# A change to a kernel

A Trainium2 kernel in Tile. Each change is traced through the code before it is run; then its result is given, and at the end why.

## The inputs

From the reference program:

~~~python
D_MODEL = 2048
BATCH = 1
SEQ = 1024
DEPTH = 1
DEC_BATCH = 1
DEC_SEQ = 512
PAST_LEN = 128
MIX_WIDTH = D_MODEL
HEAD_DIM = 128
ATTN_WIDTH = MIX_WIDTH // 2
N_HEADS = ATTN_WIDTH // HEAD_DIM
N_KV = 2
GROUP = N_HEADS // N_KV
KV_WIDTH = N_KV * HEAD_DIM
WINDOW = 128
BLOCK = 128
ROPE_THETA = 10000.0
GMLP_WIDTH = MIX_WIDTH - ATTN_WIDTH
GMLP_HEAD_DIM = 128
N_GMLP_HEADS = GMLP_WIDTH // GMLP_HEAD_DIM
CHUNK = 128
PLE_DIM = 256
EPS = 1e-6
IN_SPLITS = (
    ATTN_WIDTH,
    ATTN_WIDTH + KV_WIDTH,
    ATTN_WIDTH + 2 * KV_WIDTH,
    2 * ATTN_WIDTH + 2 * KV_WIDTH,
    2 * ATTN_WIDTH + 2 * KV_WIDTH + GMLP_WIDTH,
    2 * ATTN_WIDTH + 2 * KV_WIDTH + 2 * GMLP_WIDTH,
)
IN_WIDTH = 2 * ATTN_WIDTH + 2 * KV_WIDTH + 3 * GMLP_WIDTH
kernel_name = "hymba_window_gqa_gmlp_sandwich_ple_encoder"
_drawn_inputs = setup_inputs
def setup_inputs(seed: int = 0) -> dict:
    key = jax.random.key(seed)
    ks = jax.random.split(key, 16)
    f = jnp.float32
    nrm = jax.random.normal
    return {
        "x_prompt": nrm(ks[0], (BATCH, SEQ, D_MODEL), f),
        "x_sample": nrm(ks[1], (DEC_BATCH, DEC_SEQ, D_MODEL), f),
        "p_prompt": nrm(ks[2], (DEPTH, BATCH, SEQ, PLE_DIM), f),
        "p_sample": nrm(ks[3], (DEPTH, DEC_BATCH, DEC_SEQ, PLE_DIM), f),
        "pre_norm_g": 1.0 + 0.05 * nrm(ks[4], (DEPTH, D_MODEL), f),
        "w_in": nrm(ks[5], (DEPTH, D_MODEL, IN_WIDTH), f) * D_MODEL ** -0.5,
        "attn_sink": 0.5 * nrm(ks[6], (DEPTH, N_HEADS), f),
        "gmlp_ln_g": 1.0 + 0.05 * nrm(ks[7], (DEPTH, GMLP_WIDTH), f),
        "gmlp_ln_b": 0.02 * nrm(ks[8], (DEPTH, GMLP_WIDTH), f),
        "gmlp_ws": nrm(ks[9], (DEPTH, N_GMLP_HEADS, CHUNK, CHUNK), f) * CHUNK ** -0.5,
        "gmlp_bs": 1.0 + 0.05 * nrm(ks[10], (DEPTH, N_GMLP_HEADS, CHUNK), f),
        "w_out": nrm(ks[11], (DEPTH, MIX_WIDTH, D_MODEL), f) * MIX_WIDTH ** -0.5,
        "post_norm_g": 1.0 + 0.05 * nrm(ks[12], (DEPTH, D_MODEL), f),
        "w_pe": nrm(ks[13], (DEPTH, PLE_DIM, D_MODEL), f) * PLE_DIM ** -0.5,
        "w_pg": nrm(ks[14], (DEPTH, D_MODEL, D_MODEL), f) * D_MODEL ** -0.5,
    }
def setup_inputs(seed=0):
    import zlib
    import numpy as np
    out = dict(_drawn_inputs(seed))
    spreads = {}
    factors = {'attn_sink': 8.0, 'gmlp_ln_b': 6.411}
    for name, (base, spread) in spreads.items():
        noise = np.random.default_rng([zlib.crc32(name.encode()), seed]).standard_normal(out[name].shape)
        drawn = base * np.exp(spread * noise) if base else spread * noise
        out[name] = __import__('jax').numpy.asarray(drawn.astype(out[name].dtype))
    for name, factor in factors.items():
        out[name] = (out[name] * factor).astype(out[name].dtype)
    return out
~~~

## The kernel

This version passes the check below. Parts that the changes do not touch are left out, as marked.

~~~python
import heapq
from contextlib import ExitStack
import concourse.bass as bass
import concourse.tile as tile
from concourse import mybir
from concourse.masks import make_identity
from concourse._compat import with_exitstack
F32 = mybir.dt.float32
F32R = mybir.dt.float32r
AF = mybir.ActivationFunctionType
ALU = mybir.AluOpType
P = 128
D = 2048
KT = D // P
T = 512
NH = 8
EPS = 1e-6
SCALE = float(P) ** -0.5
TOK = 1536
HT = TOK // 2
CH = HT // 2
NB = TOK // P
HB = HT // P
ORDER = (3, 5, 7, 1, 4, 2, 6)
A_OF = {1: (1, (0, 0), (1, 1)), 2: (1, (1, 0), (1, 1)), 3: (0, (0, 0)), 4: (0, (1, 1)),
        5: (1, (0, 0), (0, 1)), 6: (-1, (1, 0), (0, 0)), 7: (-1, (0, 1), (1, 1))}
B_OF = {1: (1, (0, 0), (1, 1)), 2: (0, (0, 0)), 3: (-1, (0, 1), (1, 1)), 4: (-1, (1, 0), (0, 0)),
        5: (0, (1, 1)), 6: (1, (0, 0), (0, 1)), 7: (1, (1, 0), (1, 1))}
class Line:
    def __init__(self):
        self.now = 0.0
        self.jobs = []
# ... lines 33 to 49 stand in the diff
        while self.jobs and self.jobs[0][0] <= self.now:
            self._step()
# ... lines 52 to 59 stand in the diff
    nc = tc.nc
    const = ctx.enter_context(tc.tile_pool(name="const", bufs=1))
    ap_ = ctx.enter_context(tc.tile_pool(name="ap", bufs=8))
    arp = ctx.enter_context(tc.tile_pool(name="arp", bufs=8))
    wtp = ctx.enter_context(tc.tile_pool(name="wtp", bufs=3))
    wrp = ctx.enter_context(tc.tile_pool(name="wrp", bufs=4))
    cp = ctx.enter_context(tc.tile_pool(name="cp", bufs=16))
    wk = ctx.enter_context(tc.tile_pool(name="wk", bufs=6))
    s4p = ctx.enter_context(tc.tile_pool(name="s4p", bufs=5))
    pp = ctx.enter_context(tc.tile_pool(name="pp", bufs=4))
    small = ctx.enter_context(tc.tile_pool(name="small", bufs=2))
# ... lines 71 to 77 stand in the diff
    def four(name, shape=None, dt=F32):
        return s4p.tile(shape or [P, 1024], dt, tag="s4", name=name)
    def banks(name):
        return psm.tile([P, 2, T], F32, tag="ps", name=name)
    def side(name):
        return pss.tile([P, T], F32, tag="sd", name=name)
    def scratch(name, shape):
        return dram.tile(shape, F32, tag=name, name=name)
    def load(dst, src):
        nc.sync.dma_start(out=dst, in_=src)
    store = load
    ident = const.tile([P, P], F32, tag="ident", name="ident")
    make_identity(nc, ident)
    ones = const.tile([P, P], F32, tag="ones", name="ones")
    nc.vector.memset(ones, 1.0)
    nhalf = const.tile([P, HB], F32, tag="nhalf", name="nhalf")
    nc.vector.memset(nhalf, -0.5)
    def add(eng, o, a, b):
        eng.tensor_tensor(out=o, in0=a, in1=b, op=ALU.add)
    def sub(eng, o, a, b):
        eng.tensor_tensor(out=o, in0=a, in1=b, op=ALU.subtract)
# ... lines 99 to 106 stand in the diff
    def mm3(ps, l, r, start, stop, us):
        nc.tensor.matmul(ps, lhsT=l[0], rhs=r[0], start=start, stop=False)
        nc.tensor.matmul(ps, lhsT=l[0], rhs=r[1], start=False, stop=False)
        nc.tensor.matmul(ps, lhsT=l[1], rhs=r[0], start=False, stop=stop)
        line.spend(3 * us)
    def cols(c, n):
        return [("c", c + i) for i in range(n)]
    def grps(c, n, off=0):
        return [("g", c, off + i * P) for i in range(n)]
    w_k, w_v = grps(0, 2), grps(0, 2, 256)
    w_ga = cols(4, 4) + cols(12, 4)
    w_q = cols(8, 4) + cols(16, 4)
    w_u = cols(20, 4) + cols(36, 4)
    w_vg = grps(24, 4) + grps(28, 4)
    w_gg = cols(32, 4) + cols(40, 4)
    w_y = grps(44, 4) + cols(48, 12)
    w_pg = grps(62, 4) + cols(66, 12)
    C_PE = 60
    def load_w(dst, f, h):
        if f[0] == "c":
            load(dst, wall[f[1], :, h * 1024:(h + 1) * 1024])
            return
        for i in range(2):
            src = wall[f[1] + 2 * h + i].rearrange("p (k n) -> p k n", k=4)
            load(dst[:, i * 512:(i + 1) * 512].rearrange("p (k n) -> p k n", k=4),
                 src[:, :, f[2]:f[2] + P])
    class Sweep:
        def __init__(self, name, a, pairs, leave):
# ... lines 135 to 141 stand in the diff
        for kh, n in quarters:
# ... lines 143 to 171 stand in the diff
        if pr == 3:
            sw.u[i] = cp.tile([P, HT], F32, tag="c", name=f"u{nm}")
            nc.scalar.activation(halves(sw.u[i]), p, AF.Copy)
            return
        if pr == 5:
            sw.v[i] = cp.tile([P, HT], F32, tag="c", name=f"v{nm}")
        u, v = halves(sw.u[i]), halves(sw.v[i])
        if pr == 7:
            sub(V, v, p, v)
            return
        if pr == 1:
            add(V, v, v, p)
# ... lines 184 to 192 stand in the diff
            add(V, v, v, p)
            sub(V, u, u, p)
# ... lines 195 to 260 stand in the diff
    mask_sb = const.tile([P, 3 * P], F32, tag="mask", name="mask_sb")
    lng = const.tile([P, NH], F32, tag="lng", name="lng")
    lnb = const.tile([P, NH], F32, tag="lnb", name="lnb")
    tab = {}
# ... lines 265 to 307 stand in the diff
    vg_d = [scratch(f"vg{h}", [HB, P, 1024]) for h in range(2)]
    gu_d = [[scratch(f"gu{i}_{h}", [P, HT]) for h in range(2)] for i in range(8)]
    gum_d = [[scratch(f"gum{i}_{h}", [P, HT]) for h in range(2)] for i in range(8)]
    at_d = [[scratch(f"at{g}_{h}", [4, P, HT]) for h in range(2)] for g in range(2)]
    m1 = [[scratch(f"ma{i}_{h}", [P, HT]) for h in range(2)] for i in range(8)]
# ... lines 313 to 321 stand in the diff
        for s, e, p in segs:
            c, sn = tab["cos"][:, p:p + e - s], tab["sin"][:, p:p + e - s]
# ... lines 324 to 333 stand in the diff
            for j in range(3):
                s = c * CH + j * P
# ... lines 336 to 391 stand in the diff
        h, off = n // HB, (n % HB) * P
        r = [work(f"aq{nm}"), work(f"ak{nm}")]
# ... lines 394 to 492 stand in the diff
                V.scalar_tensor_tensor(out=tab["bt"][:, s], in0=ps[:, i * P:(i + 1) * P],
                                       scalar=lnb[:, hd:hd + 1], in1=b[:, s], op0=ALU.mult, op1=ALU.add)
    def mixing(h, c):
# ... lines 496 to 503 stand in the diff
            for hf in range(2):
# ... lines 505 to 544 stand in the diff
    tvg, tu = tagged(w_vg, "vg"), tagged(w_u, "u")
    tga, tgg = tagged(w_ga, "ga"), tagged(w_gg, "gg")
    ty, tpg = tagged(w_y, "y"), tagged(w_pg, "pg")
    vgu = list(zip(tvg, tu))
    m_ = [m1, m2]
# ... lines 550 to 655 stand in the diff
    return w.reshape(KT, P, n, P).transpose(2, 1, 0, 3).reshape(n, P, KT * P)
def _groups(w):
    n = w.shape[1] // T
    return w.reshape(4, 4, P, n, T).transpose(3, 0, 2, 1, 4).reshape(4 * n, P, 4 * T)
def kernel(**inputs):
    import numpy as np
    import concourse.bacc as _bacc
    from concourse.bass_utils import run_bass_kernel_spmd as _run
    a = {k: np.asarray(v) for k, v in inputs.items()}
    xT = np.ascontiguousarray(np.concatenate([a["x_prompt"][0], a["x_sample"][0]], 0).T)
    pT = np.ascontiguousarray(np.concatenate([a["p_prompt"][0, 0], a["p_sample"][0, 0]], 0).T)
    w_in, w_out, w_pe, w_pg = a["w_in"][0], a["w_out"][0], a["w_pe"][0], a["w_pg"][0]
    q, ga = _columns(w_in[:, 0:1024]), _columns(w_in[:, 1536:2560])
    u, gg = _columns(w_in[:, 2560:3584]), _columns(w_in[:, 4608:5632])
    parts = [_groups(w_in[:, 1024:1536]), ga[0:4], q[0:4], ga[4:8], q[4:8], u[0:4],
             _groups(w_in[:, 3584:4608]), gg[0:4], u[4:8], gg[4:8]]
    parts += [_groups(w_out[:, 0:512]), _columns(w_out[:, 512:])]
    parts.append(w_pe.reshape(2, P, 2, 8, P).transpose(2, 1, 3, 0, 4).reshape(2, P, 2048))
    parts += [_groups(w_pg[:, 0:512]), _columns(w_pg[:, 512:])]
    wall = np.ascontiguousarray(np.concatenate(parts, 0))
    e = np.arange(0, P, 2, dtype=np.float32) / np.float32(P)
    inv = (np.float32(1.0) / (10000.0 ** e.astype(np.float64)).astype(np.float32)).astype(np.float32)
# ... lines 678 to 684 left out
    arrays = {
        "xT": xT, "pT": pT, "wall": wall,
        "pre_g": cn(a["pre_norm_g"][0].reshape(KT, P).T),
        "post_g": cn(a["post_norm_g"][0].reshape(KT, P).T),
# ... lines 689 to 696 left out
    args = [nc.dram_tensor(n, v.shape, F32, kind="ExternalInput").ap() for n, v in arrays.items()]
    args.append(nc.dram_tensor("outT", (D, 3 * T), F32, kind="ExternalOutput").ap())
# ... lines 699 to 703 left out
~~~

## The check

Each version is built for the chip and then run in the instruction-level simulator with its race detector on. The run must end, and the outputs must be finite and agree with the reference within bounds. A version can fail by a data race, a semaphore race, a deadlock, NaN or inf, wrong values, a read of memory that it has not written, or a refusal by the build. The simulator fills memory that was never written with NaN and refuses most reads of bytes that still belong to an earlier tile. Tile gives a tile its slot at its first write; tiles of one tag take their slots in the order in which the code first writes them, while other ready work may be reordered; a deadlock over slots is found when the kernel is built.

## Change 1, to the kernel above

~~~diff
--- before.py
+++ after.py
@@ -33,17 +33,15 @@
         self.count = 0
     def spawn(self, gen, after=0.0):
         self.count += 1
-        job = [gen, False]
-        heapq.heappush(self.jobs, (self.now + after, self.count, job))
-        return job
+        heapq.heappush(self.jobs, (self.now + after, self.count, gen))
     def _step(self):
-        due, c, job = heapq.heappop(self.jobs)
+        due, c, gen = heapq.heappop(self.jobs)
         self.now = max(self.now, due)
         try:
-            wait = next(job[0])
-            heapq.heappush(self.jobs, (self.now + wait, c, job))
+            wait = next(gen)
+            heapq.heappush(self.jobs, (max(self.now, due) + wait, c, gen))
         except StopIteration:
-            job[1] = True
+            pass
     def spend(self, us):
         self.now += us
     def run_due(self):
@@ -52,8 +50,11 @@
     def until(self, done):
         while not done():
             self._step()
-    def finish(self, job):
-        self.until(lambda: job[1])
+def lazy(make):
+    yield from make()
+def when(done):
+    while not done():
+        yield 0.5
 @with_exitstack
 def tile_encoder_layer(ctx: ExitStack, tc: tile.TileContext, xT, pT, wall, pre_g, post_g, sink,
                        ln_g, ln_b, wsT, bs, cos, sin, mask, out):
@@ -71,7 +72,8 @@
     psm = ctx.enter_context(tc.tile_pool(name="psm", bufs=2, space=bass.MemoryType.PSUM))
     pss = ctx.enter_context(tc.tile_pool(name="pss", bufs=4, space=bass.MemoryType.PSUM))
     dram = ctx.enter_context(tc.tile_pool(name="dram", bufs=1, space=bass.MemoryType.DRAM))
-    ctx.enter_context(tc.manual_schedule(engines={mybir.EngineType.PE}))
+    E = mybir.EngineType
+    ctx.enter_context(tc.manual_schedule(engines={E.PE, E.DVE, E.Activation, E.Pool, E.SP}))
     line = Line()
     def work(name):
         return wk.tile([P, HT], F32, tag="wk", name=name)
@@ -99,8 +101,9 @@
     def mul(eng, o, a, b):
         eng.tensor_tensor(out=o, in0=a, in1=b, op=ALU.mult)
     V, G = nc.vector, nc.gpsimd
-    def split_to(src, hi, lo):
+    def split_to(src, hi, lo, us=1.2):
         nc.scalar.activation(hi, src, AF.Copy)
+        yield us
         sub(V, lo, src, hi.bitcast(F32))
     def halves(t):
         return t.rearrange("p (c x) -> p c x", c=2)
@@ -135,7 +138,8 @@
             self.name, self.a, self.pairs, self.leave = name, a, pairs, leave
             n = len(pairs)
             self.u, self.v = [None] * n, [None] * n
-    def make_weights(sw, pr, i):
+    weights, raw, operands = {}, {}, {}
+    def make_weights(j, sw, pr, i):
         nm = f"{sw.name}{pr}_{i}"
         sign, *quarters = B_OF[pr]
         rs = []
@@ -143,29 +147,30 @@
             r = wrp.tile([P, 1024], F32, tag="wr", name=f"wr{nm}_{n}{kh}")
             load_w(r, sw.pairs[i][n][0], kh)
             rs.append(r)
+        yield 9.0
         if sign:
             (add if sign > 0 else sub)(G, rs[0], rs[0], rs[1])
+            yield 3.5
         w = wtp.tile([P, 2, 1024], F32R, tag="wt", name=f"wt{nm}")
-        split_to(rs[0], w[:, 0, :], w[:, 1, :])
-        return w
-    def fetch_operand(sw, pr, k):
+        yield from split_to(rs[0], w[:, 0, :], w[:, 1, :])
+        weights[j] = w
+    def fetch_operand(s, sw, pr, k):
         nm = f"{sw.name}{pr}_{k}"
         sign, *quarters = A_OF[pr]
         rs = []
         for pool, tag, (th, kh) in zip((arp, wk), ("ar", "wk"), quarters):
-            src = sw.a[th][kh][k]
-            if src[0] == "sb":
-                return src[1]
             r = pool.tile([P, HT], F32, tag=tag, name=f"ar{nm}_{th}{kh}")
-            load(r, src[1])
+            load(r, sw.a[th][kh][k])
             rs.append(r)
         if sign:
+            yield 9.0
             (add if sign > 0 else sub)(V, rs[0], rs[0], rs[1])
-        return rs[0]
-    def split_operand(sw, pr, k, r):
+        raw[s, k] = rs[0]
+    def split_operand(s, sw, pr, k):
+        yield from when(lambda: (s, k) in raw)
         a = ap_.tile([P, 2, HT], F32R, tag="a", name=f"a{sw.name}{pr}_{k}")
-        split_to(r, a[:, 0, :], a[:, 1, :])
-        return a
+        yield from split_to(raw.pop((s, k)), a[:, 0, :], a[:, 1, :], 1.0)
+        operands[s, k] = a
     def leave_product(sw, pr, i, ps):
         nm = f"{sw.name}_{i}"
         p = ps[:, :, 0:CH]
@@ -184,9 +189,13 @@
             add(V, u, u, p)
             return
         n, h = {5: (1, 0), 4: (0, 0), 2: (0, 1), 6: (1, 1)}[pr]
-        if pr in (5, 4):
+        if pr == 5:
+            nc.scalar.activation(v, p, AF.Copy)
             o = work(f"o{nm}_{pr}")
-            add(V, halves(o), u if pr == 5 else v, p)
+            add(V, halves(o), u, p)
+        elif pr == 4:
+            o = work(f"o{nm}_{pr}")
+            add(V, halves(o), v, p)
             nc.scalar.activation(v, p, AF.Copy)
         elif pr == 2:
             o = sw.v[i]
@@ -195,66 +204,70 @@
         else:
             o = sw.u[i]
             add(V, u, u, p)
-        sw.leave(sw.pairs[i][n], h, o)
-    def rstd_rows(acc, name):
+        yield 1.3
+        yield from sw.leave(sw.pairs[i][n], h, o)
+    def norm_job(acc, name, into):
         ps = side(f"ss_{name}")
         for t in range(HB):
             nc.tensor.matmul(ps[:, t:t + 1], lhsT=acc[:, t * P:(t + 1) * P], rhs=ones[:, 0:1],
                              start=True, stop=True)
         line.spend(0.5)
+        yield 0.8
         col = small.tile([P, HB], F32, tag="rstd", name=f"rstd_{name}")
         V.tensor_scalar(out=col, in0=ps[:, 0:HB], scalar1=1.0 / D, scalar2=EPS,
                         op0=ALU.mult, op1=ALU.add)
+        yield 0.4
         G.tensor_tensor(out=col, in0=col, in1=nhalf, op=ALU.pow)
+        yield 2.0
         dg = work(f"dg_{name}")
         V.tensor_tensor(out=dg.rearrange("p (t q) -> p t q", t=HB),
                         in0=ident.unsqueeze(1).broadcast_to([P, HB, P]),
                         in1=col.unsqueeze(2).broadcast_to([P, HB, P]), op=ALU.mult)
-        return dg
-    def rstd_bcast(dg, name):
+        yield 2.0
         rb = four(f"rb_{name}")
         for c in range(2):
             ps = side(f"rb_{name}{c}")
             nc.tensor.matmul(ps[:, 0:CH], lhsT=ones, rhs=dg[:, c * CH:(c + 1) * CH], start=True, stop=True)
             line.spend(0.65)
             nc.scalar.activation(rb[:, c * CH:(c + 1) * CH], ps[:, 0:CH], AF.Copy)
-        return rb
-    def norm_job(acc, name, into):
-        yield 0.1
-        dg = rstd_rows(acc, name)
-        yield 4.0
-        into.append(rstd_bcast(dg, name))
-    def accumulate(acc, first, x, name, eng):
+        yield 0.8
+        into.append(rb)
+    def accumulate(acc, first, x, sq, eng):
         if first:
             nc.scalar.activation(acc[:, 0:HT], x, AF.Square)
             return
-        sq = work(f"sq{name}")
         nc.scalar.activation(sq, x, AF.Square)
+        yield 1.2
         add(eng, acc[:, 0:HT], acc[:, 0:HT], sq)
     pre_sb = const.tile([P, KT], F32, tag="pre", name="pre_sb")
+    pq, wpe, x0, x_acc, x_rb, x_sum = {}, {}, {}, [], [], [0, 0]
     def pe_operand(k, h):
         r = arp.tile([P, HT], F32, tag="ar", name=f"pr{k}_{h}")
         load(r, pT[k * P:(k + 1) * P, h * HT:(h + 1) * HT])
+        yield 5.0
         a = ap_.tile([P, 2, HT], F32R, tag="a", name=f"pa{k}_{h}")
-        split_to(r, a[:, 0, :], a[:, 1, :])
-        return a
+        yield from split_to(r, a[:, 0, :], a[:, 1, :], 1.0)
+        pq[k, h] = a
     def pe_weights(i):
         r = wrp.tile([P, 1024], F32, tag="wr", name=f"wrpe{i}")
         load(r, wall[C_PE + i // 2, :, (i % 2) * 1024:(i % 2 + 1) * 1024])
+        yield 4.5
         w = wtp.tile([P, 2, 1024], F32R, tag="wt", name=f"wtpe{i}")
-        split_to(r, w[:, 0, :], w[:, 1, :])
-        return w
-    wpe = [pe_weights(0)]
-    pq = [[pe_operand(k, h) for k in range(2)] for h in range(2)]
-    wpe += [pe_weights(1), pe_weights(2)]
-    load(pre_sb, pre_g)
-    x0, x_acc, x_rb = [], [], []
-    x_acc.append(four("accx0"))
-    for k in range(KT):
+        yield from split_to(r, w[:, 0, :], w[:, 1, :])
+        wpe[i] = w
+    def x0_tile(k):
         t = cp.tile([P, HT], F32, tag="c", name=f"x0_{k}")
         load(t, xT[k * P:(k + 1) * P, 0:HT])
-        x0.append(t)
-        accumulate(x_acc[0], k == 0, t, f"x0_{k}", G)
+        x0[k] = t
+        yield 7.0 + 0.6 * k
+        if k == 0:
+            x_acc.append(four("accx0"))
+        yield from accumulate(x_acc[0], k == 0, t, None if k == 0 else work(f"sq{k}"), G)
+        x_sum[0] += 1
+    def after(done, *gens):
+        yield from when(done)
+        for g in gens:
+            line.spawn(g)
     post_sb = const.tile([P, KT], F32, tag="post", name="post_sb")
     sink_sb = const.tile([P, NH], F32, tag="sink", name="sink_sb")
     nsink = const.tile([P, NH], F32, tag="nsink", name="nsink")
@@ -265,43 +278,74 @@
     def load_late():
         load(post_sb, post_g)
         load(sink_sb, sink.partition_broadcast(P))
-        V.tensor_scalar(out=nsink, in0=sink_sb, scalar1=-1.0, scalar2=None, op0=ALU.mult)
         load(mask_sb, mask)
         for t, src in ((lng, ln_g), (lnb, ln_b)):
             load(t, src.rearrange("o (h p) -> p (o h)", p=P))
-    def load_angles():
         for nm, src in (("cos", cos), ("sin", sin)):
             tab[nm] = four(nm)
             load(tab[nm], src)
+        yield 9.0
+        V.tensor_scalar(out=nsink, in0=sink_sb, scalar1=-1.0, scalar2=None, op0=ALU.mult)
     pe_d = [[scratch(f"pe{j}_{h}", [P, HT]) for h in range(2)] for j in range(KT)]
-    nj = None
-    for j in range(16):
-        if j == 6:
-            wpe.append(pe_weights(3))
-        if j == 11:
-            nj = line.spawn(norm_job(x_acc[0], "x0", x_rb))
-        w = wpe[j // 4]
-        for h in range(2):
-            ps = banks(f"pspe{j}_{h}")
-            for k in range(2):
-                a = (j % 4) * 256 + k * P
-                for c in range(2):
-                    mm3(ps[:, c, 0:CH], [w[:, s, a:a + P] for s in range(2)],
-                        [pq[h][k][:, s, c * CH:(c + 1) * CH] for s in range(2)], k == 0, k == 1, 0.1733)
-            line.run_due()
-            o = work(f"pe{j}_{h}")
-            V.tensor_copy(out=halves(o), in_=ps[:, :, 0:CH])
-            store(pe_d[j][h], o)
-    line.finish(nj)
-    load_late()
+    def leave_pe(j, h, ps):
+        o = arp.tile([P, HT], F32, tag="ar", name=f"pe{j}_{h}")
+        V.tensor_copy(out=halves(o), in_=ps[:, :, 0:CH])
+        yield 1.6
+        store(pe_d[j][h], o)
+    line.spawn(pe_weights(0))
+    for k in range(2):
+        line.spawn(pe_operand(k, 0))
+    for k in range(2):
+        line.spawn(pe_operand(k, 1), 0.1)
+    line.spawn(pe_weights(1), 0.2)
+    line.run_due()
+    line.spend(0.3)
+    line.run_due()
+    load(pre_sb, pre_g)
+    for k in range(KT):
+        line.spawn(x0_tile(k), 0.1)
+    line.spawn(after(lambda: x_sum[0] == KT, lazy(lambda: norm_job(x_acc[0], "x0", x_rb))), 20.0)
+    def embed():
+        for j in range(16):
+            line.until(lambda: j // 4 in wpe)
+            if j in (1, 6):
+                line.spawn(pe_weights(2 + j // 4))
+            if j == 8:
+                line.spawn(load_late())
+            if j == 12:
+                line.spawn(make_weights(1, *items[1]))
+            w = wpe[j // 4]
+            for h in range(2):
+                line.until(lambda: (0, h) in pq and (1, h) in pq)
+                ps = banks(f"pspe{j}_{h}")
+                for k in range(2):
+                    a = (j % 4) * 256 + k * P
+                    for c in range(2):
+                        mm3(ps[:, c, 0:CH], [w[:, s, a:a + P] for s in range(2)],
+                            [pq[k, h][:, s, c * CH:(c + 1) * CH] for s in range(2)], k == 0, k == 1, 0.1733)
+                    line.run_due()
+                line.spawn(leave_pe(j, h, ps), 0.1)
     hn = [[[scratch(f"h{t}{q}_{k}", [P, HT]) for k in range(8)] for q in range(2)] for t in range(2)]
     def normed(t, k, rb):
         V.scalar_tensor_tensor(out=t, in0=t, scalar=pre_sb[:, k:k + 1], in1=rb[:, 0:HT],
                                op0=ALU.mult, op1=ALU.mult)
     def quarters(tile_of):
-        return [[[("d", tile_of(8 * q + k, t)) for k in range(8)] for q in range(2)] for t in range(2)]
+        return [[[tile_of(8 * q + k, t) for k in range(8)] for q in range(2)] for t in range(2)]
     a_x = quarters(lambda k, t: hn[t][k // 8][k % 8])
-    a_x0 = [[list(q) for q in t] for t in a_x]
+    embedded = []
+    def first_operand(k):
+        if k >= 4:
+            yield from when(lambda: embedded)
+        raw[0, k] = x0[k]
+        yield from split_operand(0, sweeps[0], 3, k)
+    def x0_normed():
+        yield from when(lambda: x_rb)
+        for k in range(KT):
+            normed(x0[k], k, x_rb[0])
+            if k < 8:
+                line.spawn(first_operand(k), 1.3)
+            yield 2.2
+            store(hn[0][k // 8][k % 8], x0[k])
     q_d = [[scratch(f"q{g}_{h}", [4, P, HT]) for h in range(2)] for g in range(2)]
     k_d = [scratch(f"k{g}", [P, TOK]) for g in range(2)]
     v_d = [scratch(f"v{g}", [NB, P, P]) for g in range(2)]
@@ -313,9 +357,9 @@
     m2 = [[scratch(f"mm{i}_{h}", [P, HT]) for h in range(2)] for i in range(8)]
     y_d = [[scratch(f"y{k}_{h}", [P, HT]) for h in range(2)] for k in range(KT)]
     x2_d = [[scratch(f"x2{k}_{h}", [P, HT]) for h in range(2)] for k in range(KT)]
-    pending = []
-    y_acc, y_rb = [None, None], [[], []]
+    y_acc, y_rb, y_sum = [None, None], [[], []], [0, 0]
     attended, mixed = set(), set()
+    vg_left, qkv_left = [0, 0], [0]
     def rope(o, h, dst, name):
         b = work(f"rb{name}")
         segs = ((0, HT, 0),) if h == 0 else ((0, 256, HT), (256, HT, 0))
@@ -324,10 +368,12 @@
             mul(V, b[0:64, s:e], o[64:128, s:e], sn[64:128])
             mul(V, b[64:128, s:e], o[0:64, s:e], sn[0:64])
             mul(G, o[:, s:e], o[:, s:e], c)
+        yield 4.5
         add(G, o, o, b)
+        yield 3.0
         store(dst, o)
-    def turned(o, name, dst):
-        yield 8.0
+        qkv_left[0] += 1
+    def turned(o, name, dst, left, i):
         t = work(f"tn{name}")
         for c in range(2):
             ps = side(f"tn{name}{c}")
@@ -336,56 +382,70 @@
                 nc.tensor.transpose(ps[:, j * P:(j + 1) * P], o[:, s:s + P], ident)
             line.spend(0.33)
             nc.scalar.activation(t[:, c * CH:(c + 1) * CH], ps[:, 0:CH], AF.Copy)
+        yield 2.5
         store(dst, t.rearrange("p (t d) -> p t d", t=HB))
+        left[i] += 1
+    come = {}
+    def prepare(f, h):
+        kind, i = f[1], f[2]
+        nm = f"{kind}{i}_{h}"
+        if kind == "ga":
+            line.until(lambda: all((i // 4, n) in attended for n in range(h * HB, (h + 1) * HB)))
+            t = come[kind, i, h] = work(f"at{nm}")
+            load(t, at_d[i // 4][h][i % 4])
+        elif kind == "gg":
+            line.until(lambda: all((h, c) in mixed for c in range(2)))
+            t = come[kind, i, h] = work(f"gm{nm}")
+            load(t, gum_d[i][h])
+        elif kind == "pg":
+            t, x = come[kind, i, h] = work(f"lp{nm}"), four(f"lx{nm}")
+            load(t, pe_d[i][h])
+            load(x[:, 0:HT], x2_d[i][h])
     def leave(f, h, o):
         kind, i = f[1], f[2]
         nm = f"{kind}{i}_{h}"
         if kind == "q":
-            rope(o, h, q_d[i // 4][h][i % 4], nm)
+            yield from rope(o, h, q_d[i // 4][h][i % 4], nm)
         elif kind == "k":
-            rope(o, h, k_d[i][:, h * HT:(h + 1) * HT], nm)
+            yield from rope(o, h, k_d[i][:, h * HT:(h + 1) * HT], nm)
         elif kind == "v":
-            pending.append(line.spawn(turned(o, nm, v_d[i][h * HB:(h + 1) * HB].rearrange("t p d -> p t d"))))
+            yield 3.0
+            yield from turned(o, nm, v_d[i][h * HB:(h + 1) * HB].rearrange("t p d -> p t d"), qkv_left, 0)
         elif kind == "vg":
             nc.scalar.activation(o, o, AF.Gelu)
-            pending.append(line.spawn(turned(
-                o, nm, vg_d[h][:, :, i * P:(i + 1) * P].rearrange("t p d -> p t d")), 1.5))
+            yield 5.0
+            yield from turned(o, nm, vg_d[h][:, :, i * P:(i + 1) * P].rearrange("t p d -> p t d"), vg_left, h)
         elif kind == "u":
             nc.scalar.activation(o, o, AF.Gelu)
+            yield 1.8
             store(gu_d[i][h], o)
-        elif kind == "ga":
-            line.until(lambda: all((i // 4, n) in attended for n in range(h * HB, (h + 1) * HB)))
-            t = work(f"at{nm}")
-            load(t, at_d[i // 4][h][i % 4])
+        elif kind in ("ga", "gg"):
             nc.scalar.activation(o, o, AF.Silu)
-            mul(V, o, o, t)
-            store(m1[i][h], o)
-        elif kind == "gg":
-            line.until(lambda: all((h, c) in mixed for c in range(2)))
-            t = work(f"gm{nm}")
-            load(t, gum_d[i][h])
-            nc.scalar.activation(o, o, AF.Silu)
-            mul(V, o, o, t)
-            store(m2[i][h], o)
+            yield 1.2
+            mul(V, o, o, come.pop((kind, i, h)))
+            yield 1.8
+            store((m1 if kind == "ga" else m2)[i][h], o)
         elif kind == "y":
             if y_acc[h] is None:
                 y_acc[h] = four(f"accy{h}")
-                accumulate(y_acc[h], True, o, nm, V)
+                yield from accumulate(y_acc[h], True, o, None, V)
             else:
-                accumulate(y_acc[h], False, o, nm, V)
+                yield from accumulate(y_acc[h], False, o, work(f"sqy{nm}"), V)
+            y_sum[h] += 1
             store(y_d[i][h], o)
         elif kind == "pg":
-            t, x = work(f"lp{nm}"), work(f"lx{nm}")
-            load(t, pe_d[i][h])
-            load(x, x2_d[i][h])
+            t, x = come.pop((kind, i, h))
             nc.scalar.activation(o, o, AF.Sigmoid)
+            yield 1.2
             mul(V, o, o, t)
-            add(G, o, o, x)
+            yield 1.5
+            add(G, o, o, x[:, 0:HT])
+            yield 3.0
             store(out[i * P:(i + 1) * P, h * HT:(h + 1) * HT], o)
     def span_of(n):
         lo, hi = (0, 8) if n < 8 else (8, 12)
         return max(lo, n - 1), min(hi, n + 2)
-    def attend_qk(g, n):
+    def attend_qk(g, n, into):
         b0, b1 = span_of(n)
         w = (b1 - b0) * P
         nm = f"{g}_{n}"
@@ -394,99 +454,124 @@
         load(r[0][:, 0:512].rearrange("p (i t) -> p i t", i=4),
              q_d[g][h][:, :, off:off + P].rearrange("i p t -> p i t"))
         load(r[1][:, 0:w], k_d[g][:, b0 * P:b1 * P])
+        yield 9.0
         q = four(f"qs{nm}", [P, 2, 512], F32R)
         ks = four(f"ks{nm}", [P, 2, 512], F32R)
-        split_to(r[0][:, 0:512], q[:, 0, :], q[:, 1, :])
-        split_to(r[1][:, 0:w], ks[:, 0, 0:w], ks[:, 1, 0:w])
-        return q, ks
-    def attend_v(g, n):
+        nc.scalar.activation(q[:, 0, :], r[0][:, 0:512], AF.Copy)
+        nc.scalar.activation(ks[:, 0, 0:w], r[1][:, 0:w], AF.Copy)
+        yield 0.8
+        sub(V, q[:, 1, :], r[0][:, 0:512], q[:, 0, :].bitcast(F32))
+        yield 0.6
+        sub(V, ks[:, 1, 0:w], r[1][:, 0:w], ks[:, 0, 0:w].bitcast(F32))
+        yield 1.2
+        into.append((q, ks))
+    def attend_v(g, n, into):
         b0, b1 = span_of(n)
         w = (b1 - b0) * P
         nm = f"{g}_{n}"
         r = work(f"av{nm}")
         load(r[:, 0:w].rearrange("p (b d) -> p b d", b=b1 - b0), v_d[g][b0:b1].rearrange("b p d -> p b d"))
+        yield 9.0
         vs = four(f"vs{nm}", [P, 2, 512], F32R)
-        split_to(r[:, 0:w], vs[:, 0, 0:w], vs[:, 1, 0:w])
-        return vs
-    def attend(g, n, q, ks, nxt):
+        yield from split_to(r[:, 0:w], vs[:, 0, 0:w], vs[:, 1, 0:w], 0.8)
+        yield 0.8
+        into.append(vs)
+    def attend(g, n, got):
         b0, b1 = span_of(n)
         m0 = (b0 - n + 1) * P
         nb = b1 - b0
         w = nb * P
         nm = f"{g}_{n}"
         h, off = n // HB, (n % HB) * P
+        yield from when(lambda: got)
+        q, ks = got.pop()
         mx = small.tile([P, 4], F32, tag="mx", name=f"mx{nm}")
         sm = small.tile([P, 4], F32, tag="sm", name=f"sm{nm}")
         es = small.tile([P, 4], F32, tag="es", name=f"es{nm}")
-        vs = attend_v(g, n)
-        ps_ = []
-        for i in range(4):
+        gv = []
+        line.spawn(attend_v(g, n, gv), 1.0)
+        ss, ps_ = [], []
+        def reduce(i):
             hd = 4 * g + i
-            s = side(f"s{nm}_{i}")
-            mm3(s[:, 0:w], [q[:, x, i * P:(i + 1) * P] for x in range(2)],
-                [ks[:, x, 0:w] for x in range(2)], True, True, w / 2400. + 0.0133)
             p = pp.tile([P, 3 * P], F32, tag="p", name=f"p{nm}_{i}")
-            V.tensor_tensor_reduce(out=p[:, 0:w], in0=s[:, 0:w], in1=mask_sb[:, m0:m0 + w],
+            V.tensor_tensor_reduce(out=p[:, 0:w], in0=ss[i][:, 0:w], in1=mask_sb[:, m0:m0 + w],
                                    op0=ALU.add, op1=ALU.min, scale=-SCALE,
                                    scalar=nsink[:, hd:hd + 1], accum_out=mx[:, i:i + 1])
-            nc.scalar.activation(p[:, 0:w], p[:, 0:w], AF.Exp, scale=-1.0, bias=mx[:, i:i + 1],
+            ps_.append(p)
+        def expo(i):
+            nc.scalar.activation(ps_[i][:, 0:w], ps_[i][:, 0:w], AF.Exp, scale=-1.0, bias=mx[:, i:i + 1],
                                  accum_out=sm[:, i:i + 1])
-            ps_.append(p)
-            yield 0.8
+        for i in range(6):
+            if i < 4:
+                ss.append(side(f"s{nm}_{i}"))
+                mm3(ss[i][:, 0:w], [q[:, x, i * P:(i + 1) * P] for x in range(2)],
+                    [ks[:, x, 0:w] for x in range(2)], True, True, w / 2400. + 0.0133)
+            if 1 <= i < 5:
+                reduce(i - 1)
+            if i >= 2:
+                expo(i - 2)
+            yield 1.0
         add(V, es, mx, sink_sb[:, 4 * g:4 * g + 4])
+        yield 0.3
         nc.scalar.activation(es, es, AF.Exp)
+        yield 0.6
         add(V, sm, sm, es)
         V.reciprocal(out=sm, in_=sm)
+        yield 0.6
         for i in range(4):
             nc.scalar.activation(ps_[i][:, 0:w], ps_[i][:, 0:w], AF.Copy, scale=sm[:, i:i + 1])
-        if nxt is not None:
-            nxt()
-        yield 12.0
-        pts = []
+        yield 4.0
+        pts = {}
         def turn(b):
             tp = side(f"t{nm}_{b}")
             for i in range(4):
                 nc.tensor.transpose(tp[:, i * P:(i + 1) * P], ps_[i][:, b * P:(b + 1) * P], ident)
             line.spend(0.43)
-            pt = four(f"pt{nm}_{b}", [P, 2, 512], F32R)
-            split_to(tp, pt[:, 0, :], pt[:, 1, :])
-            pts.append(pt)
+            yield 0.4
+            pt = pts[b] = four(f"pt{nm}_{b}", [P, 2, 512], F32R)
+            yield from split_to(tp, pt[:, 0, :], pt[:, 1, :], 0.9)
         def weigh(b):
             mm3(o, [vs[:, x, b * P:(b + 1) * P] for x in range(2)],
                 [pts[b][:, x, :] for x in range(2)], b == 0, b == nb - 1, 0.2266)
-        turn(0)
-        yield 1.0
-        turn(1)
-        yield 5.0
+        yield from turn(0)
+        yield from turn(1)
+        yield from when(lambda: gv)
+        vs = gv[0]
+        yield 2.0
         o = side(f"o{nm}")
         weigh(0)
         if nb > 2:
-            turn(2)
-        yield 4.0
+            yield from turn(2)
+            yield 2.0
         for b in range(1, nb):
             weigh(b)
+        yield 0.8
         t = work(f"ao{nm}")
         nc.scalar.activation(t[:, 0:512], o, AF.Copy)
+        yield 1.5
         store(at_d[g][h][:, :, off:off + P].rearrange("i p t -> p i t"),
               t[:, 0:512].rearrange("p (i t) -> p i t", i=4))
         attended.add((g, n))
     def attention(h):
         jobs = [(g, n) for n in range(h * HB, (h + 1) * HB) for g in range(2)]
-        got = [attend_qk(*jobs[0])]
-        yield 9.0
+        got = [[] for _ in jobs]
+        line.spawn(attend_qk(*jobs[0], got[0]))
+        yield 12.0
         for i, jb in enumerate(jobs):
-            nxt = (lambda: got.append(attend_qk(*jobs[i + 1]))) if i + 1 < len(jobs) else None
-            yield from attend(*jb, *got.pop(0), nxt)
+            if i + 1 < len(jobs):
+                line.spawn(attend_qk(*jobs[i + 1], got[i + 1]), 10.0)
+            yield from attend(*jb, got[i])
     def mix_tables():
         tab["ws"], tab["bt"] = four("ws"), four("bt")
         load(tab["ws"], wsT)
         b = four("bs_b")
         load(b, bs.partition_broadcast(P))
-        yield 4.0
+        yield 9.0
         for j in range(2):
             ps = side(f"wsum{j}")
             nc.tensor.matmul(ps, lhsT=ones, rhs=tab["ws"][:, j * 512:(j + 1) * 512], start=True, stop=True)
             line.spend(0.87)
+            yield 1.0
             for i in range(4):
                 hd = 4 * j + i
                 s = slice(hd * P, (hd + 1) * P)
@@ -496,8 +581,11 @@
         vn = []
         for t in range(3):
             z = four(f"vn{h}{c}{t}")
+            load(z, vg_d[h][3 * c + t])
+            vn.append(z)
+        yield 9.0
+        for t, z in enumerate(vn):
             nm = f"{h}{c}{t}"
-            load(z, vg_d[h][3 * c + t])
             sb = small.tile([P, 2, 6], F32, tag="st", name=f"st{nm}")
             mv = small.tile([P, 2], F32, tag="mv", name=f"mv{nm}")
             rv = small.tile([P, 1], F32, tag="rv", name=f"rv{nm}")
@@ -505,40 +593,47 @@
                 V.bn_stats(out=sb[:, hf, :], in_=z[:, hf * 512:(hf + 1) * 512])
             V.bn_aggr(out=mv, in_=sb)
             V.tensor_scalar(out=rv, in0=mv[:, 1:2], scalar1=EPS, scalar2=None, op0=ALU.add)
+            yield 2.0
             G.tensor_tensor(out=rv, in0=rv, in1=nhalf[:, 0:1], op=ALU.pow)
+            yield 3.0
             V.tensor_scalar(out=z, in0=z, scalar1=mv[:, 0:1], scalar2=rv[:, 0:1],
                             op0=ALU.subtract, op1=ALU.mult)
-            vn.append(z)
+        yield 3.0
+        for hd in range(8):
+            line.spawn(mix_head(h, c, hd, vn))
             yield 3.0
-        yield 8.0
-        for hd in range(8):
-            s = slice(hd * P, (hd + 1) * P)
-            ps = side(f"mx{h}{c}{hd}")
-            for t in range(3):
-                nc.tensor.matmul(ps[:, t * P:(t + 1) * P], lhsT=vn[t][:, s], rhs=tab["ws"][:, s],
-                                 start=True, stop=True)
-            line.spend(0.66)
-            m = work(f"mx{h}{c}{hd}")
-            load(m[:, CH:HT], gu_d[hd][h][:, c * CH:(c + 1) * CH])
-            V.scalar_tensor_tensor(out=m[:, 0:CH].rearrange("p (t q) -> p t q", t=3),
-                                   in0=ps[:, 0:CH].rearrange("p (t q) -> p t q", t=3),
-                                   scalar=lng[:, hd:hd + 1],
-                                   in1=tab["bt"][:, s].unsqueeze(1).broadcast_to([P, 3, P]),
-                                   op0=ALU.mult, op1=ALU.add)
-            mul(G, m[:, 0:CH], m[:, 0:CH], m[:, CH:HT])
-            store(gum_d[hd][h][:, c * CH:(c + 1) * CH], m[:, 0:CH])
-            yield 2.5
+        yield from when(lambda: mix_count.get((h, c)) == 8)
         mixed.add((h, c))
+    mix_count = {}
+    def mix_head(h, c, hd, vn):
+        s = slice(hd * P, (hd + 1) * P)
+        m = work(f"mx{h}{c}{hd}")
+        load(m[:, CH:HT], gu_d[hd][h][:, c * CH:(c + 1) * CH])
+        ps = side(f"mx{h}{c}{hd}")
+        for t in range(3):
+            nc.tensor.matmul(ps[:, t * P:(t + 1) * P], lhsT=vn[t][:, s], rhs=tab["ws"][:, s],
+                             start=True, stop=True)
+        line.spend(0.66)
+        yield 0.5
+        V.scalar_tensor_tensor(out=m[:, 0:CH].rearrange("p (t q) -> p t q", t=3),
+                               in0=ps[:, 0:CH].rearrange("p (t q) -> p t q", t=3),
+                               scalar=lng[:, hd:hd + 1],
+                               in1=tab["bt"][:, s].unsqueeze(1).broadcast_to([P, 3, P]),
+                               op0=ALU.mult, op1=ALU.add)
+        yield 7.0
+        mul(V, m[:, 0:CH], m[:, 0:CH], m[:, CH:HT])
+        yield 1.5
+        store(gum_d[hd][h][:, c * CH:(c + 1) * CH], m[:, 0:CH])
+        mix_count[h, c] = mix_count.get((h, c), 0) + 1
     def small_jobs():
+        yield from when(lambda: qkv_left[0] == 24)
         yield from attention(0)
         yield from mix_tables()
         for h in range(2):
-            while not all(left[f"vg{h}"]):
-                yield 2.0
+            yield from when(lambda: vg_left[h] == 8)
             for c in range(2):
                 yield from mixing(h, c)
         yield from attention(1)
-    left = {"vg0": [False], "vg1": [False]}
     def tagged(ws, kind):
         return [(w, kind, i) for i, w in enumerate(ws)]
     tk, tv, tq = tagged(w_k, "k"), tagged(w_v, "v"), tagged(w_q, "q")
@@ -550,106 +645,111 @@
     a_y = quarters(lambda k, t: m_[k // 8][k % 8][t])
     a_p = quarters(lambda k, t: x2_d[k][t])
     sweeps = [
-        Sweep("a", a_x0, [tuple(tk), tuple(tv)] + [tuple(tq[2 * i:2 * i + 2]) for i in range(4)] + vgu[0:2], leave),
+        Sweep("a", a_x, [tuple(tk), tuple(tv)] + [tuple(tq[2 * i:2 * i + 2]) for i in range(4)] + vgu[0:2], leave),
         Sweep("b", a_x, vgu[2:8], leave),
         Sweep("c", a_x, list(zip(tgg, tga)), leave),
         Sweep("y", a_y, [(ty[i], ty[i + 8]) for i in range(8)], leave),
         Sweep("p", a_p, [(tpg[i], tpg[i + 8]) for i in range(8)], leave),
     ]
     todo = {}
-    def along(name, pr, i, fn):
-        todo.setdefault((name, pr, i), []).append(fn)
+    def along(name, pr, i, gen, after=0.0):
+        todo.setdefault((name, pr, i), []).append((gen, after))
     def x1_squares(k):
         t = work(f"x1_{k}")
+        load(t, xT[k * P:(k + 1) * P, HT:TOK])
+        yield 9.0
         if k == 0:
             x_acc.append(four("accx1"))
+        yield from accumulate(x_acc[1], k == 0, t, t, G)
+        x_sum[1] += 1
+        if x_sum[1] == KT:
+            line.spawn(norm_job(x_acc[1], "x1", x_rb), 2.5)
+    def x1_normed(k):
+        t = work(f"xb{k}") if k < 12 else cp.tile([P, HT], F32, tag="c", name=f"xb{k}")
         load(t, xT[k * P:(k + 1) * P, HT:TOK])
-        accumulate(x_acc[1], k == 0, t, f"x1_{k}", G)
-    def x1_normed(k):
-        line.until(lambda: len(x_rb) > 1)
-        t = work(f"xb{k}")
-        load(t, xT[k * P:(k + 1) * P, HT:TOK])
+        if k >= 8:
+            r = arp.tile([P, HT], F32, tag="ar", name=f"ara7_{k - 8}")
+            load(r, a_x[0][1][k - 8])
+        yield 9.0
+        yield from when(lambda: len(x_rb) > 1)
         normed(t, k, x_rb[1])
+        yield 1.4
+        if k >= 8:
+            sub(V, r, r, t)
+            raw[2, k - 8] = r
         store(hn[1][k // 8][k % 8], t)
     for k in range(KT):
-        along("a", 3, k // 2, lambda k=k: x1_squares(k))
-    along("a", 5, 0, load_angles)
-    along("a", 5, 0, lambda: pending.append(line.spawn(norm_job(x_acc[1], "x1", x_rb), 4.0)))
+        along("a", 3, k // 2, x1_squares(k), 4.0 * (k % 2))
     for k in range(8):
-        along("a", 5, 2 + k // 2, lambda k=k: x1_normed(8 + k))
-        along("a", 7, k, lambda k=k: x1_normed(k))
-    def x2_tile(k, h):
-        line.until(lambda: y_rb[h])
-        y, x = work(f"y{k}_{h}"), work(f"x{k}_{h}")
-        load(y, y_d[k][h])
+        along("a", 5, 2 + (k + 4) % 8 // 2, x1_normed(8 + k), 4.0 * (k % 2))
+        along("a", 1, k, x1_normed(k))
+    def x2_tile(k, h, direct=None):
+        y = four(f"y{k}_{h}")
+        x = work(f"x{k}_{h}") if direct is None else arp.tile([P, HT], F32, tag="ar", name=f"x{k}_{h}")
+        load(y[:, 0:HT], y_d[k][h])
         load(x, xT[k * P:(k + 1) * P, h * HT:(h + 1) * HT])
-        V.scalar_tensor_tensor(out=y, in0=y, scalar=post_sb[:, k:k + 1], in1=y_rb[h][0][:, 0:HT],
-                               op0=ALU.mult, op1=ALU.mult)
-        add(G, x, x, y)
+        yield 9.0
+        yield from when(lambda: y_rb[h])
+        V.scalar_tensor_tensor(out=y[:, 0:HT], in0=y[:, 0:HT], scalar=post_sb[:, k:k + 1],
+                               in1=y_rb[h][0][:, 0:HT], op0=ALU.mult, op1=ALU.mult)
+        yield 2.0
+        add(V, x, x, y[:, 0:HT])
+        if direct is not None:
+            raw[direct, k] = x
+        yield 1.8
         store(x2_d[k][h], x)
-    along("y", 2, 0, lambda: pending.append(line.spawn(norm_job(y_acc[0], "y0", y_rb[0]), 9.0)))
-    along("p", 3, 0, lambda: pending.append(line.spawn(norm_job(y_acc[1], "y1", y_rb[1]), 9.0)))
+    S_P = 4 * len(ORDER)
+    for h in range(2):
+        name = ("y", 2, 0) if h == 0 else ("p", 3, 0)
+        along(*name, after(lambda h=h: y_sum[h] == KT, lazy(lambda h=h: norm_job(y_acc[h], f"y{h}", y_rb[h]))), 1.0)
     for k in range(8):
-        along("y", 2, 2 + k * 6 // 8, lambda k=k: x2_tile(k, 0))
-        along("y", 6, k, lambda k=k: x2_tile(8 + k, 0))
-        along("p", 3, 2 + k * 6 // 8, lambda k=k: x2_tile(8 + k, 1))
-        along("p", 5, k, lambda k=k: x2_tile(k, 1))
+        along("y", 2, 1 + k * 7 // 8, x2_tile(8 + k, 0), 2.0)
+        along("y", 6, k, x2_tile(k, 0, S_P))
+        along("p", 3, 1 + k * 7 // 8, x2_tile(8 + k, 1), 2.0)
+        along("p", 1, k, x2_tile(k, 1))
     segs = [(sw, pr) for sw in sweeps for pr in ORDER]
     items = [(sw, pr, i) for sw, pr in segs for i in range(len(sw.pairs))]
-    weights, raw, operands = {}, {}, {}
-    def ahead(j):
-        if j < len(items):
-            sw, pr, i = items[j]
-            weights[j] = make_weights(sw, pr, i)
-    def fetch(s, ks):
-        if s < len(segs):
-            raw.setdefault(s, []).extend(fetch_operand(*segs[s], k) for k in ks)
-    def split(s):
-        if s < len(segs):
-            operands[s] = [split_operand(*segs[s], k, r) for k, r in enumerate(raw.pop(s))]
-    ahead(0)
-    for k in range(8):
-        normed(x0[k], k, x_rb[0])
-        store(hn[0][0][k], x0[k])
-        a_x0[0][0][k] = ("sb", x0[k])
-        if k == 1:
-            ahead(1)
-    fetch(0, range(8))
-    split(0)
-    for k in range(8):
-        a_x0[0][0][k] = a_x[0][0][k]
-        normed(x0[k + 8], k + 8, x_rb[0])
-        store(hn[0][1][k], x0[k + 8])
+    made_along = {(0, k) for k in range(8)} | {(2, k) for k in range(8)} | {(S_P, k) for k in range(8)}
+    line.spawn(make_weights(0, *items[0]), 34.0)
+    line.spawn(x0_normed(), 25.0)
+    embed()
+    pq.clear()
+    embedded.append(True)
+    line.spawn(make_weights(2, *items[2]))
     j = 0
     for s, (sw, pr) in enumerate(segs):
         n = len(sw.pairs)
+        out_of = {5: (1, 0), 4: (0, 0), 2: (0, 1), 6: (1, 1)}.get(pr)
         for i in range(n):
-            ahead(j + 2)
-            for fn in todo.get((sw.name, pr, i), ()):
-                fn()
-            fetch(s + 1, [k for k in range(8) if n - 6 + k // 2 == i])
-            if i == n - 1:
-                split(s + 1)
-            w, a = weights.pop(j), operands[s]
+            if j + 3 < len(items):
+                line.spawn(make_weights(j + 3, *items[j + 3]), 1.5)
+            if out_of:
+                prepare(sw.pairs[i][out_of[0]], out_of[1])
+            for gen, due in todo.get((sw.name, pr, i), ()):
+                line.spawn(gen, due)
+            for k in range(8):
+                if s + 1 < len(segs) and n - 6 + k // 2 == i and (s + 1, k) not in made_along:
+                    line.spawn(fetch_operand(s + 1, *segs[s + 1], k), 0.6 + 4.0 * (k % 2))
+            line.run_due()
+            line.until(lambda: j in weights)
+            w = weights.pop(j)
             ps = banks(f"ps{sw.name}{pr}_{i}")
             for k in range(8):
+                line.until(lambda: (s, k) in operands)
+                a = operands[s, k]
                 for c in range(2):
                     mm3(ps[:, c, 0:CH], [w[:, x, k * P:(k + 1) * P] for x in range(2)],
-                        [a[k][:, x, c * CH:(c + 1) * CH] for x in range(2)], k == 0, k == 7, 0.1733)
+                        [a[:, x, c * CH:(c + 1) * CH] for x in range(2)], k == 0, k == 7, 0.1733)
+                if i == n - 1:
+                    del operands[s, k], a
+                    if s + 1 < len(segs):
+                        line.spawn(split_operand(s + 1, *segs[s + 1], k), 0.2)
                 line.run_due()
-            leave_product(sw, pr, i, ps)
+            line.spawn(leave_product(sw, pr, i, ps), 0.2)
+            del w, ps
             j += 1
-        del operands[s]
         if pr == ORDER[-1] and sw.name == "a":
-            for x in list(pending):
-                line.finish(x)
-            pending.clear()
             line.spawn(small_jobs())
-        if sw.name == "b" and pr in (4, 2):
-            for x in list(pending):
-                line.finish(x)
-            pending.clear()
-            left["vg0" if pr == 4 else "vg1"][0] = True
     line.until(lambda: not line.jobs)
 def _columns(w):
     n = w.shape[1] // P
~~~

### Trace

1. The diff in order.
- `Line`: jobs become bare generators; `finish` goes, `when` and `lazy` come.
- `manual_schedule` grows from PE to PE, DVE, Activation, Pool and SP. No printed pool changes: `wk` 6, `s4` 5, `ar` 8, `a` 8, `wr` 4, `wt` 3, `c` 16, `sd` 4, `ps` 2.
- `split_to`, `make_weights`, `fetch_operand` and `split_operand` become generators filling `weights`, `raw`, `operands`.
- `leave_product` copies `v` to ACT earlier for product 5, yields, then runs `leave`.
- Norm, accumulate, embedding and x0 work become jobs; `pe` outputs move from `wk` to `ar`.
- `prepare` loads gate and residual inputs (`at`, `gm`, `lp` in `wk`, `lx` in `s4`) at the head of an item.
- Attention and mixing spread over yields; `mix_head` is its own job.
- `x1_normed` and `x2_tile` feed `raw` directly; the main loop spawns weights three items ahead.

2. Mechanics. Five queues now follow the traced order. A tile takes its slot at its first write. If that write finds every slot held by tiles whose last access is traced later on the same queue, nothing can free one. The question for each tag is how many tiles are live, in trace order, at a first write. `line.now` gives that order: one k step is 2 × 3 × 0.1733 = 1.04 us, and one item is 8.3 us plus what side jobs spend.

3. Weights. `wr`: item j+3 loads at +1.5, adds after 9.0, splits after 3.5 and finishes after 1.2, about 15 us in all. Two items of two tiles make 4 of 4. `wt`: embedding weights 0 to 3 reuse the slot of `wpe[0]` for the fourth, spawned at j = 6, after the j = 0..3 matmuls are traced. `weights[1]` comes at j = 12, when `wpe[3]` is live. Closed by the trace order.

4. Does `c` overflow in sweep a? x0 has 16 tiles. Tiles 0..7 end at the split for product 3 and tiles 8..15 after their stores. In product 5, u holds 8; `(k + 4) % 8 // 2` puts k = 12..15 at items 2 and 3, so up to 4 `xb` join v0..v3: 16 of 16. It fits.

5. `s4`. In attention the peak is `vs`, two `pt`, and the next `qs` and `ks`: 5. `pt2` is written after `weigh(0)`, so `pt0` is finished. Mixing holds `ws`, `bt` and three `vn`: 5. In y product 2: `rb_y0`, `accy1` and one to three `y` tiles. These close.

6. DRAM order. Could a fetch be traced before its store? p product 2 fetches x2(k,1) in p product 4, items 2..5. `x2_tile(7, 1)` is spawned at item 7 of p product 1 and stores about 13 us later, in item 0 or 1 of product 4. p product 7 reads x2(8+k,1): the last spawn is p product 3 item 7 + 2.0, stored near item 1 of product 5, while k = 7 is fetched at item 5. For gate inputs, `line.until(... attended ...)` and `mixed` precede the loads. No early read appears.

7. New operands. `mul(V, m...)` reads SBUF; Pool operands remain SBUF; the PSUM readers are ACT and DVE with one PSUM input each. The Trainium skill's PSUM page allows VectorE at most one PSUM tensor input, and `tensor_tensor_reduce` has its mask in SBUF. `o = side(...)` makes sd tiles `t0`, `t1`, `o`, `t2`: 4 banks, after the scores are consumed. Closed.

8. `wk`, six slots, sweep c product 5, a middle item i with 2 <= i <= 5. `prepare` loads `at_i` at 0; it is consumed by `mul(V, o, o, come.pop(...))` at 8.3 + 0.2 + 1.3 + 1.2, about 11.0. `at_{i+1}` loads at 8.3. The fetches for product 7 take two quarters, the second from `wk`: k even at 0.6, k odd at 4.6, each held through `yield 9.0`, to 9.6 and 13.6. At 8.5, `o = work(f"o{nm}_{pr}")` is written by DVE. Live without small jobs: `at_i`, `at_{i+1}`, two fetch tiles, `o`: 5 of 6.

9. Do small jobs run then? `small_jobs` starts after sweep a. One `attend` sums to about 22 us of yields and steps land only at `run_due`, so nearer 30. Twelve jobs take about 260 to 380 us against sweep b's 7 × 50 = 350 plus side spends. Mixing follows: four rounds of about 60 us or more. Attention(0) or mixing is therefore active in c product 5, and mixing or attention(1) in c product 4, where the same five tiles arise with `gm` in place of `at` and fetches for product 2.

10. Their `wk` demand. `attend_qk` holds `aq` and `ak` for more than 11 us, longer than one item, so the window spans a boundary: 5 + 2 = 7. `mix_head` holds `m` from load through 0.5, 7.0 and 1.5, spawned every 3.0: three live, 5 + 3 = 8. Six slots exist.

11. Does the excess only stall? At the `o` write DVE stands at its queue head. The holders' remaining accesses are the fetch adds (DVE), `mul` on `at_i` (DVE), the `sub` of `aq`/`ak` (DVE), or for `m` the `mul(V...)` and a store after it. All are traced later, behind the `o` write. An excess at a fetch load alone could drain through an earlier DVE add; this one cannot.

12. Can the phases miss each other? A mixing round has a gap of some 30 to 40 us without `m` tiles, and the fetch stretch is about 36 us, so product 5 alone might slip through. Product 4 repeats the case with a different phase, and attention leaves no gap that long.

13. Forecast: dataflow, DRAM order and the other pools close. The `wk` tag carries 7 or 8 live tiles against 6 at a DVE first write in sweep c, so a slot deadlock found at build is the likeliest failure. The doubt is the exact phase of the jobs, which rests on summed yields. If it passes, this access is the riskiest, closed only by a `mixing` gap falling on both fetch stretches.

Verdict before the run: it deadlocks (chance of passing: 45 in 100).

### Result

The version deadlocked.

~~~text
DeadlockException: Deadlock detected!
Tile mx012_10110 (needed by I-10111, InstDMACopy from kernel.py::89) is waiting for a slot of tag 'wk' of pool 'wk' (bufs=6); all of that tag's slots are held by arc7_0_11_10108, atga1_0_10016, atga2_0_10093, mx010_10046, mx011_10074, oc_1_5_10104.
Tile mx016_10256 (needed by I-10257, InstMatmult from kernel.py::614) is waiting for a slot of tag 'sd' of pool 'pss' (bufs=4); all of that tag's slots are held by mx012_10112, mx013_10150, mx014_10178, mx015_10221.
If the tiles on a line above must be live at the same time, raise bufs= for their tag or give some of them another tag.
  line 799, in kernel: with tile.TileContext(nc, schedule_with_timeline_sim=True) as tc:
~~~

## Trying a fix

Steps 8, 10 and 11 found it. On the first `wk` line the six holders are `arc7_0_11`, `atga1_0`, `atga2_0`, `oc_1_5`, `mx010` and `mx011`; the load of `mx012`, I-10111, heads SP before `mx010`'s store. The `sd` line only follows. Fetches and small jobs need a trace-time limit.

~~~diff
--- before.py
+++ after.py
@@ -78,4 +78,8 @@
     def work(name):
         return wk.tile([P, HT], F32, tag="wk", name=name)
+    lent = [0]
+    def take(n, cap):
+        yield from when(lambda: lent[0] + n <= cap)
+        lent[0] += n
     def four(name, shape=None, dt=F32):
         return s4p.tile(shape or [P, 1024], dt, tag="s4", name=name)
@@ -159,4 +163,6 @@
         sign, *quarters = A_OF[pr]
         rs = []
+        if sign:
+            yield from take(1, 2)
         for pool, tag, (th, kh) in zip((arp, wk), ("ar", "wk"), quarters):
             r = pool.tile([P, HT], F32, tag=tag, name=f"ar{nm}_{th}{kh}")
@@ -166,4 +172,5 @@
             yield 9.0
             (add if sign > 0 else sub)(V, rs[0], rs[0], rs[1])
+            lent[0] -= 1
         raw[s, k] = rs[0]
     def split_operand(s, sw, pr, k):
@@ -451,4 +458,5 @@
         nm = f"{g}_{n}"
         h, off = n // HB, (n % HB) * P
+        yield from take(2, 3)
         r = [work(f"aq{nm}"), work(f"ak{nm}")]
         load(r[0][:, 0:512].rearrange("p (i t) -> p i t", i=4),
@@ -464,4 +472,5 @@
         yield 0.6
         sub(V, ks[:, 1, 0:w], r[1][:, 0:w], ks[:, 0, 0:w].bitcast(F32))
+        lent[0] -= 2
         yield 1.2
         into.append((q, ks))
@@ -470,4 +479,5 @@
         w = (b1 - b0) * P
         nm = f"{g}_{n}"
+        yield from take(1, 3)
         r = work(f"av{nm}")
         load(r[:, 0:w].rearrange("p (b d) -> p b d", b=b1 - b0), v_d[g][b0:b1].rearrange("b p d -> p b d"))
@@ -475,4 +485,5 @@
         vs = four(f"vs{nm}", [P, 2, 512], F32R)
         yield from split_to(r[:, 0:w], vs[:, 0, 0:w], vs[:, 1, 0:w], 0.8)
+        lent[0] -= 1
         yield 0.8
         into.append(vs)
@@ -547,4 +558,5 @@
             weigh(b)
         yield 0.8
+        yield from take(1, 3)
         t = work(f"ao{nm}")
         nc.scalar.activation(t[:, 0:512], o, AF.Copy)
@@ -552,4 +564,5 @@
         store(at_d[g][h][:, :, off:off + P].rearrange("i p t -> p i t"),
               t[:, 0:512].rearrange("p (i t) -> p i t", i=4))
+        lent[0] -= 1
         attended.add((g, n))
     def attention(h):
@@ -608,4 +621,5 @@
     def mix_head(h, c, hd, vn):
         s = slice(hd * P, (hd + 1) * P)
+        yield from take(1, 3)
         m = work(f"mx{h}{c}{hd}")
         load(m[:, CH:HT], gu_d[hd][h][:, c * CH:(c + 1) * CH])
@@ -625,4 +639,5 @@
         yield 1.5
         store(gum_d[hd][h][:, c * CH:(c + 1) * CH], m[:, 0:CH])
+        lent[0] -= 1
         mix_count[h, c] = mix_count.get((h, c), 0) + 1
     def small_jobs():
~~~

Fetches and small jobs together hold at most three `wk` tiles, fetches alone two. Sweep c adds two gate tiles and one `o`; sweep p adds two `lp` and two `o`: six either way. No holder waits for another token, so the trace ends. Delayed attention keeps `s4` at five. The risks are the exact phases, with several totals exactly full, and a later fault in y or p. Chance of passing: 66 in 100.

The patched version deadlocked.

~~~text
DeadlockException: Deadlock detected!
Tile wtb5_3_5751 (needed by I-5752, InstActivation from kernel.py::109) is waiting for a slot of tag 'wt' of pool 'wtp' (bufs=3); all of that tag's slots are held by wtb5_0_5485, wtb5_1_5586, wtb5_2_5687.
If the tiles on a line above must be live at the same time, raise bufs= for their tag or give some of them another tag.
  line 814, in kernel: with tile.TileContext(nc, schedule_with_timeline_sim=True) as tc:
~~~

### A second try, on top of the first

The first message is gone; the first patch fell short by exposing another fault. The new one has a single line: `wtb5_3` lacks a `wt` slot at I-5752, an ACT copy in `split_to`, while `wtb5_0`, `wtb5_1` and `wtb5_2` hold all three. `B_OF[5]` has sign 0, so the weights of item 3, spawned 1.5 into item 0, reach the tile after another 9.0, at 10.5. An unhindered item lasts 8.3, but attention's tokens now delay fetches, and `line.until(lambda: (s, k) in operands)` runs jobs inside item 0. The write is then traced ahead of item 0's last matmuls, which alone free `wtb5_0`. The change had tied slot reuse to elapsed time only. The wait has to be on the item finished, so that it holds for any stall.

~~~diff
--- before.py
+++ after.py
@@ -144,4 +144,5 @@
             self.u, self.v = [None] * n, [None] * n
     weights, raw, operands = {}, {}, {}
+    finished = [0]
     def make_weights(j, sw, pr, i):
         nm = f"{sw.name}{pr}_{i}"
@@ -156,4 +157,5 @@
             (add if sign > 0 else sub)(G, rs[0], rs[0], rs[1])
             yield 3.5
+        yield from when(lambda: j < finished[0] + 3)
         w = wtp.tile([P, 2, 1024], F32R, tag="wt", name=f"wt{nm}")
         yield from split_to(rs[0], w[:, 0, :], w[:, 1, :])
@@ -764,4 +766,5 @@
             del w, ps
             j += 1
+            finished[0] = j
         if pr == ORDER[-1] and sw.name == "a":
             line.spawn(small_jobs())
~~~

The weights of item j now wait until item j-3 is traced, so from item 3 on `wt` holds three at most whatever stalls occur. Items 0 to 2 pass the wait at once. Waiting weights keep their `wr` tiles, but the next pair is spawned only one item later: four of four. No cycle arises, since item j-3 never needs the weights of j. Remaining risk: other timed slot counts in c, y and p, several of them full, under shifted phases. Chance of passing: 64 in 100.

The patched version passed the check.

The patched version passed, though not run on a chip: both messages are gone, and both patches together are enough. The runs do not show that attention's tokens caused the stall, nor prove each `take` needed. The fault is cured, at the price of overlap: fetches, attention and mixing wait for one another. `prepare`, the `o` tiles, `x1_normed` and `x2_tile` still take `wk` slots by elapsed time and deserve a count.

## Why change 1 failed

A slot is released only after all of its tile's accesses. With `E.DVE` and `E.SP` in `manual_schedule`, those accesses keep traced order; before the change only PE was fixed, so other ready work could move ahead. The same rule holds for `wt`: with three slots, the write of item j's weights must not stand in a queue ahead of work that item j-3's last matmuls still need, and tracing it after those matmuls ensures this. Timing alone gives that order only while no item stalls.

On a chip. The build stops while the instructions are being ordered, so no program exists and nothing reaches a chip.

The trace in hindsight. Steps 8, 10 and 11 decided it: gate input, output, fetch tile and overlapping `m` tiles exceed six `wk` slots, and the releases are traced behind the block.

Step 13's "at a DVE first write" is false: the block is a load on SP, and two gate inputs, one output, one fetch tile and two `m` tiles fill the slots. Step 11 reasoned from the same `o` write, yet oc_1_5 already had its slot. Its "fetch adds" are subtracts for product 7, which does not change the queue. Step 8's snapshot is not the one that blocked: the output held is that of item 1, before its range 2 <= i <= 5, and one fetch tile is held, not two. Step 10's "more than 11 us" is not what the printed yields alone give: they sum to 9.8 us for `aq` and 10.4 us for `ak`. Each step also lands only at the next `run_due`, which lengthens both, and either is longer than one unhindered item.

Step 12's doubt is settled: "product 5 alone might slip through" did not hold, as mixing round h=0, c=1 met product 5. Steps 9 and 12 rested on estimated phases. Step 3 closed `wt` without a count for sweep items, and the second run shows that their order needs more than elapsed time once a main-loop item stalls.

To carry over. When more engines are put under a fixed traced order, count the tiles of each shared tag at every first write, loads on the DMA queue included, and check whether each holder's last access is traced behind that write or behind an instruction that needs it. Where a wait can stretch a step, tie slot reuse to the finished step, not to elapsed time.
